# A change to a kernel

A Trainium2 kernel in Tile. Each change is traced through the code before it is run; then its result is given, and at the end why.

## The inputs

From the reference program:

~~~python
D_MODEL = 1024
BATCH = 1
SEQ = 1024
DEPTH = 2
GRID_W = 64
CTX_LEN = 256
Q_BLOCK = 128
ROPE_THETA = 10000.0
EPS = 1e-6
N_MOD = 6
MLA_HEADS = 8
MLA_NOPE = 64
MLA_ROPE = 32
MLA_V = 64
MLA_Q_RANK = 384
MLA_KV_RANK = 256
POOL_WINDOWS = (2, 4, 8, 16)
POOL_WIDTH = 512
POOL_GROUP = POOL_WIDTH // len(POOL_WINDOWS)
MIX0_IN = MLA_Q_RANK + MLA_KV_RANK + MLA_ROPE + POOL_WIDTH
MIX0_OUT = MLA_HEADS * MLA_V + POOL_WIDTH
GQA_HEADS = 8
GQA_KV_HEADS = 2
GQA_HEAD_DIM = 128
GQA_GROUP = GQA_HEADS // GQA_KV_HEADS
GQA_Q_W = GQA_HEADS * GQA_HEAD_DIM
GQA_KV_W = GQA_KV_HEADS * GQA_HEAD_DIM
D_FF = 2816
CONV_W = 3
N_EVEN = (DEPTH + 1) // 2
N_ODD = DEPTH // 2
kernel_name = 'hybrid_mla_pool_gqa_convffn_dit'
_drawn_inputs = setup_inputs
def setup_inputs(seed: int = 0) -> dict:
    key = jax.random.key(seed)
    ks = iter(jax.random.split(key, 32))
    D = D_MODEL
    def normal(shape, scale=1.0):
        return jax.random.normal(next(ks), shape, jnp.float32) * scale
    def gain(shape):
        return 1.0 + 0.05 * normal(shape)
    return {
        'x': normal((BATCH, SEQ, D)),
        'c': normal((BATCH, D)),
        'ctx': normal((BATCH, CTX_LEN, D)),
        'c_ctx': normal((D,)),
        'w_mod': normal((DEPTH, D, N_MOD * D), D ** -0.5),
        'b_mod': normal((DEPTH, N_MOD * D), 0.02),
        'mix0_w_in': normal((N_EVEN, D, MIX0_IN), D ** -0.5),
        'mla_g_q': gain((N_EVEN, MLA_Q_RANK)),
        'mla_w_uq': normal((N_EVEN, MLA_Q_RANK, MLA_HEADS * (MLA_NOPE + MLA_ROPE)), MLA_Q_RANK ** -0.5),
        'mla_g_kv': gain((N_EVEN, MLA_KV_RANK)),
        'mla_w_uk': normal((N_EVEN, MLA_KV_RANK, MLA_HEADS * MLA_NOPE), MLA_KV_RANK ** -0.5),
        'mla_w_uv': normal((N_EVEN, MLA_KV_RANK, MLA_HEADS * MLA_V), MLA_KV_RANK ** -0.5),
        'pool_w': normal((N_EVEN, len(POOL_WINDOWS), POOL_GROUP, POOL_GROUP), POOL_GROUP ** -0.5),
        'pool_scale': gain((N_EVEN, POOL_WIDTH)),
        'mix0_w_out': normal((N_EVEN, MIX0_OUT, D), MIX0_OUT ** -0.5),
        'gqa_w_in': normal((N_ODD, D, GQA_Q_W + 2 * GQA_KV_W), D ** -0.5),
        'gqa_g_q': gain((N_ODD, GQA_HEAD_DIM)),
        'gqa_g_k': gain((N_ODD, GQA_HEAD_DIM)),
        'gqa_w_out': normal((N_ODD, GQA_Q_W, D), GQA_Q_W ** -0.5),
        'ffn_w_up': normal((DEPTH, D, 2 * D_FF), D ** -0.5),
        'ffn_conv_w': normal((DEPTH, CONV_W, D_FF), CONV_W ** -0.5),
        'ffn_conv_b': normal((DEPTH, D_FF), 0.02),
        'ffn_w_down': normal((DEPTH, D_FF, D), D_FF ** -0.5),
        'g_final': gain((D,)),
    }
def setup_inputs(seed=0):
    import zlib
    import numpy as np
    out = dict(_drawn_inputs(seed))
    spreads = {}
    factors = {'ctx': 3.414,
     'mla_g_q': 8.0,
     'mla_g_kv': 5.288,
     'gqa_g_q': 8.0,
     'gqa_g_k': 8.0,
     'ffn_conv_b': 5.111}
    for name, (base, spread) in spreads.items():
        noise = np.random.default_rng([zlib.crc32(name.encode()), seed]).standard_normal(out[name].shape)
        drawn = base * np.exp(spread * noise) if base else spread * noise
        out[name] = __import__('jax').numpy.asarray(drawn.astype(out[name].dtype))
    for name, factor in factors.items():
        out[name] = (out[name] * factor).astype(out[name].dtype)
    return out
~~~

## The kernel

This version passes the check below. Parts that the changes do not touch are left out, as marked.

~~~python
from itertools import cycle, repeat
import numpy as np
import concourse.bass as bass
import concourse.tile as tile
from concourse import mybir
F32 = mybir.dt.float32
F32R = mybir.dt.float32r
BF16 = mybir.dt.bfloat16
AF = mybir.ActivationFunctionType
ALU = mybir.AluOpType
AX = mybir.AxisListType
PSUM = bass.MemoryType.PSUM
D = 1024
NLAT = 1024
NCTX = 256
T = NLAT + NCTX
# ... lines 17 to 22 left out
LATE = 2
# ... lines 24 to 27 left out
ENGINES = {mybir.EngineType.PE, mybir.EngineType.DVE, mybir.EngineType.Activation, mybir.EngineType.Pool}
CH = {0: (0, 512), 1: (512, 512), 2: (1024, 256)}
# ... lines 30 to 32 left out
def f32(ap):
    return ap.bitcast(F32)
def backbone(tc, a):
    nc = tc.nc
    V, S, P, PE, dma = nc.vector, nc.scalar, nc.gpsimd, nc.tensor, nc.sync
    live = []
    def pool(name, bufs, side, space=None):
        kw = {} if space is None else {"space": space}
        if space is None:
# ... lines 42 to 49 left out
    def mm3(out, pairs, first=True, last=True):
        n = 3 * len(pairs)
        i = 0
        for (wh, wl), (xh, xl) in pairs:
            for w, x in ((wh, xh), (wh, xl), (wl, xh)):
                PE.matmul(out, w, x, start=first and i == 0, stop=last and i == n - 1)
                i += 1
    cpool, _ = pool("const", 1, "left")
    ident = cpool.tile([128, 128], F32, name="ident")
    cols = cpool.tile([128, NCOL], F32, name="cols")
# ... lines 60 to 64 left out
    mods = [cpool.tile([128, 48, 2], F32, name=f"mod{l}") for l in (0, 1)]
    mod = {(l, w): mods[l][:, :, w] for l in (0, 1) for w in (0, 1)}
    V.memset(f32(ones), 1.0)
    V.memset(f32(sel), 0.0)
    V.memset(f32(sel[:, 112:128]), 1.0)
    V.memset(epst, EPS)
    wpool, _ = pool("w", 1, "left")
    def wload(src, n=1024, p=None, tag="w", bufs=2, halves=True):
# ... lines 73 to 79 stand in the diff
                return hi, lo
            def low(eng=V):
                eng.tensor_sub(lo[:, :n], raw[:, :n], f32(hi[:, :n]))
                return hi, lo
            if act:
                S.copy(hi[:, :n], raw[:, :n])
            else:
                P.tensor_scalar(out=hi[:, :n], in0=raw[:, :n], scalar1=1.0, scalar2=0.0, op0=ALU.mult, op1=ALU.add)
            return low if later else low()
        return split
    def small_split(hi, lo, src, n):
        def high(c):
            P.tensor_scalar(out=hi[:, c], in0=src[:, c], scalar1=1.0, scalar2=0.0, op0=ALU.mult, op1=ALU.add)
        def low(c):
            P.tensor_sub(lo[:, c], src[:, c], f32(hi[:, c]))
        return [lambda f=f, c=slice(o, min(o + 256, n)): f(c) for o in range(0, n, 256) for f in (high, low)]
# ... lines 96 to 99 left out
    class Tmp:
# ... lines 101 to 104 left out
        def __call__(self, tag, n, dt=F32):
# ... lines 106 to 108 left out
            if tag in self.turn:
                p = self.turn[tag].pop(0)
                self.turn[tag].append(p)
                bufs = bufs if p is self.p else 1
# ... lines 113 to 116 left out
    def newton(v, ss, n, width, tmp, dst):
        S.activation(v, ss, AF.Identity, scale=1.0 / width, bias=epst[:, 0:1])
        ln = tmp("y", n)
        S.activation(ln, v, AF.Ln)
        S.activation(dst, ln, AF.Exp, scale=-0.5)
        def rest():
            V.tensor_mul(ln, dst, dst)
            V.scalar_tensor_tensor(out=v, in0=ln, scalar=-0.5, in1=v, op0=ALU.mult, op1=ALU.mult)
            V.scalar_tensor_tensor(out=dst, in0=v, scalar=1.5, in1=dst, op0=ALU.add, op1=ALU.mult)
        return rest
    def add_squares(xs, n, tmp, eng=None, acc=None):
        for j, x in enumerate(xs):
            if acc is None:
                acc = tmp("x", n)
                S.activation(acc, x, AF.Square)
            else:
                sq = tmp("y", n)
                S.activation(sq, x, AF.Square)
                (eng or (V if j >= len(xs) - 2 else P)).tensor_add(acc, acc, sq)
        return acc
    def squares(xs, n, tmp, eng=None, acc=None):
        acc = add_squares(xs, n, tmp, eng, acc)
        hi, lo = tmp.pair(n)
        S.copy(hi, acc)
        V.tensor_sub(lo, acc, f32(hi))
        return acc, hi, lo
    def total(sq, n, psb):
        _, hi, lo = sq
        bank = psb("ss")[:, :n]
        PE.matmul(bank, ones, hi, start=True, stop=False)
        PE.matmul(bank, ones, lo, start=False, stop=True)
        return bank
    def rms_of(sq, n, width, tmp, psb, dst):
        newton(sq[0], total(sq, n, psb), n, width, tmp, dst)()
    def rms(xs, n, width, tmp, psb, dst):
        rms_of(squares(xs, n, tmp), n, width, tmp, psb, dst)
    def norm(xs, n, tmp, psb):
        r = tmp("r", n)
        rms(xs, n, D, tmp, psb, r)
        return r
    def modulate(xs, r, n, m, first, tmp, dsts):
        for k, (x, dst) in enumerate(zip(xs, dsts)):
            for f in modulate1(k, x, r, n, m, first, tmp, dst):
                f()
    def modulate1(k, x, r, n, m, first, tmp, dst, pool=True, tag=None):
        even = k % 2 == 0 or not pool
        hi, lo = dst
# ... lines 164 to 166 left out
        def scale():
            t.append(tmp(tag or ("y" if even else "z"), n))
            if even:
                V.scalar_tensor_tensor(out=t[0], in0=x, scalar=sc, in1=r, op0=ALU.mult, op1=ALU.mult)
            else:
                P.tensor_mul(t[0], x, r)
                P.tensor_scalar(out=t[0], in0=t[0], scalar1=sc, scalar2=sh, op0=ALU.mult, op1=ALU.add)
        def high():
            if even:
                S.activation(hi, t[0], AF.Identity, bias=sh)
            else:
                S.copy(hi, t[0])
        def low():
            if even:
                V.scalar_tensor_tensor(out=lo, in0=t[0], scalar=sh, in1=f32(hi), op0=ALU.add, op1=ALU.subtract)
            else:
                V.tensor_sub(lo, t[0], f32(hi))
        return scale, high, low
    rowp, _ = pool("row", 1, "left")
# ... lines 186 to 195 left out
    def load_silc(tile_of):
        sil = []
        for w in (0, 1):
            sil.append(tile_of(f"silc{w}"))
            dma.dma_start(sil[w], d_sil[w].partition_broadcast(128))
        return sil
    def mod_load(l, n, k, wm=None):
        if wm is None:
            wm = wpool.tile([128, D], F32, name="wm", tag="raw", bufs=2)
        dma.dma_start(wm, a["wmod"][l, n * 8 + k])
        return wm
    def mod_cols(l, n, k, whos, wm=None, spare="y"):
        i = n * 8 + k
        wm = wm or mod_load(l, n, k)
        for j, w in enumerate(whos):
# ... lines 211 to 214 left out
            V.tensor_tensor_reduce(
                out=out, in0=wm, in1=silc[w], op0=ALU.mult, op1=ALU.add,
                scale=1.0, scalar=bmod[:, l, i : i + 1], accum_out=mod[l, w][:, i : i + 1],
            )
            if n in (1, 4):
                P.tensor_scalar(out=mod[l, w][:, i : i + 1], in0=mod[l, w][:, i : i + 1], scalar1=1.0, scalar2=1.0, op0=ALU.mult, op1=ALU.add)
    cqp, close_cqp = pool("cqp", 1, "left")
    raws, low = {}, {}
    def low_tile(dt):
        return cqp.tile([128, 512], dt, name="low", tag="low", bufs=25)
    def raw_of(mt, c):
        c0, n = CH[c]
        if mt > 6:
            if (mt, "row") not in raws:
                raws[mt, "row"] = row(1, name="raw")
            return raws[mt, "row"][:, c0 : c0 + n]
        if (mt, c) not in raws:
# ... lines 232 to 236 left out
    def low_of(mts, c):
        if c < 2:
            for mt in mts:
                low[mt, c] = low_tile(F32R), low_tile(F32R)
        else:
            t = [low_tile(F32R).rearrange("p (i n) -> p i n", i=2) for _ in mts]
            low[mts[0], c], low[mts[1], c] = (t[0][:, 0], t[1][:, 0]), (t[0][:, 1], t[1][:, 1])
            if len(mts) > 2:
                low[mts[2], c] = t[2][:, 0], t[2][:, 1]
        return [low[mt, c] for mt in mts]
    hp, close_hp = pool("h0", 1, "left")
    def alloc_h(p, c, bufs):
        n = CH[c][1]
        if n == 512:
            return [tuple(p.tile([128, 512], F32R, name="h", tag="h", bufs=bufs) for _ in "hl") for _ in range(8)]
        res = []
        for _ in range(4):
            t = [p.tile([128, 2, 256], F32R, name="h", tag="h", bufs=bufs) for _ in "hl"]
# ... lines 255 to 258 left out
        return ps.tile([128, 512], F32, name=name, tag="b", bufs=8)
    xp, close_xp = pool("xin", 1, "right")
    tmp = Tmp(xp, x=2, y=2, z=2, hi=2, lo=2, r=2, mrow=1)
    xin, H = {}, {}
    win = {}
    order = [4, 5, 6, 7, 8, 9, 3, 2, 1, 0]
    def getw(i, **kw):
        if i < len(order) and order[i] not in win:
# ... lines 267 to 273 stand in the diff
            prow = prows[mt] = row(0, name="prow")
            V.memset(prow[:, 0:PADL], 0.0)
            V.memset(prow[:, PADL + NLAT : PADC], 0.0)
            V.memset(prow[:, PADC + NCTX : PADW], 0.0)
        c0, n = CH[c]
        if mt < 4:
            o = PADL + c0 if c < 2 else PADC
            S.copy(prows[mt][:, o : o + n], b)
# ... lines 282 to 290 stand in the diff
        evac(mt, c, mm_part(mt, c))
    def load_x(c):
        c0, n = CH[c]
        xin[c] = []
        for k in range(8):
            if k % 2 == 0:
                if c == 2:
                    t2 = xp.tile([128, 512], F32, name="xin", tag="xin", bufs=4)
                    dma.dma_start(t2, a["xc"][:, k : k + 2, :])
                elif c == 0 or k < 4:
                    t2 = row(k // 2 % 2, name="xin")
            if c == 1 and k > 3:
                xin[c].append(hp.tile([128, 512], F32, name="xin", tag="h", bufs=40))
                dma.dma_start(xin[c][k], a["xl"][k, :, c0 : c0 + n])
                continue
            t = t2[:, k % 2 * n : k % 2 * n + n]
            if c < 2:
                dma.dma_start(t, a["xl"][k, :, c0 : c0 + n])
            xin[c].append(t)
    def load_mod(n, half):
        res = []
        for k in range(8):
            res.append(hp.tile([128, 512], F32, name="wn", tag="h", bufs=40))
            dma.dma_start(res[-1], a["wmodn"][n, half, k])
        return res
    def mod_rows(ws):
        b = psb("mod")[:2]
        for k in range(8):
            PE.matmul(b, scol[:, k, :], ws[k], start=k == 0, stop=k == 7)
        t = tmp("mrow", 512)[:2]
        S.copy(t, b)
        return t
    def mod_turn(n, half, t, one):
        b = psb("turn")
        for m in range(4):
            PE.transpose(b[:, 2 * m : 2 * m + 2], t[:, m * 128 : m * 128 + 128], ident[:2, :2])
# ... lines 327 to 330 left out
    def scaled(c, r):
        for x in xin[c]:
            V.tensor_mul(x, x, r)
    def shifted(c, ks):
        n, m = CH[c][1], mod[0, c // 2]
        if c not in H:
            H[c] = alloc_h(hp, c, 40)
        for k in ks:
            x, (hi, lo) = xin[c][k], H[c][k]
            sh, sc = m[:, k : k + 1], m[:, 8 + k : 9 + k]
            t = tmp("z", n)
            S.activation(hi, x, AF.Identity, scale=sc, bias=sh)
            P.tensor_scalar(out=t, in0=x, scalar1=sc, scalar2=sh, op0=ALU.mult, op1=ALU.add)
# ... lines 344 to 348 left out
    dma.dma_start(scol, a["ccol"])
    srow = wpool.tile([128, 1024], F32, name="srow", tag="raw", bufs=2)[:2]
    dma.dma_start(srow, a["cvec"])
# ... lines 352 to 356 left out
    dma.dma_start(ident, a["ident"])
    dma.dma_start(bmod, a["bmod"])
    g10 = load_mod(1, 0)
    dma.dma_start(d_sil, srow)
# ... lines 361 to 367 left out
    scaled(0, r)
# ... lines 369 to 372 left out
    split(4)
    split(5)
# ... lines 375 to 377 left out
    for t, nm in ((cols, "cols"), (convw, "convw")):
        dma.dma_start(t, a[nm])
    def parts(mts, c, ks, banks):
        for k in ks:
            for mt in mts:
                if mt not in banks:
                    banks[mt] = psb()[:, : CH[c][1]]
                mm3(banks[mt], [(wk(win[mt], k), H[c][k])], first=k == 0, last=k == 7)
        if ks[-1] == 7:
            for mt in mts:
                evac(mt, c, banks[mt])
    t0 = mod_rows(g01)
    bk = {}
    parts((4, 5), 0, range(4), bk)
    mod_turn(0, 1, t0, 0.0)
    split(6)
# ... lines 394 to 399 left out
    parts((6,), 0, range(4), bk)
# ... lines 401 to 405 left out
    parts((4, 5, 6), 0, range(4, 6), bk)
    ss1 = total(sq1, 512, psb)
    scaled(2, r2)
    rest1 = newton(sq1[0], ss1, 512, D, tmp, r1)
    parts((4, 5, 6), 0, range(6, 8), bk)
# ... lines 411 to 413 left out
    scaled(1, r1)
    shifted(1, range(8))
    parts((4, 5, 6), 2, range(8), {})
    parts((4, 5, 6), 1, range(8), {})
# ... lines 418 to 421 left out
    tmp = Tmp(tp, x=3, y=2, hi=2, lo=2, r=1)
    edge = tp.tile([128, 4, 16], F32, name="edge")
    dma.dma_start(edge, a["edge"])
    rt = tp.tile([128, 2, NLAT], F32, name="rt")
    dma.dma_start(rt, a["rt"])
    d_qr = tc.dram_tile([4, 128, T], F32, name="d_qr")
    d_kr = tc.dram_tile([2, 32, T], F32, name="d_kr")
    d_po = tc.dram_tile([4, 2, 128, T], F32, name="d_po")
    jobs = [(0, n, k) for n in (2, 3) for k in range(8)]
    ph = tp.tile([128, 512], F32R, name="ph")
    pl = tp.tile([128, 512], F32R, name="pl")
    class LowRank:
        def __init__(self, mts, width, gcol, c):
            self.mts, self.width, self.gcol, self.c, self.n = mts, width, gcol, c, CH[c][1]
            self.xs = [raw_of(mt, c) for mt in mts]
            self.sq = squares(self.xs, self.n, tmp, V)
        def sum(self):
            self.ss = total(self.sq, self.n, psb)
# ... lines 440 to 453 stand in the diff
            cs, sn = rt[:rows, 0, c0 : c0 + n], rt[:rows, 1, c0 : c0 + n]
            res = []
            for x, y, op in ((e, o, ALU.subtract), (o, e, ALU.add)):
                r, r2 = tmp("x", n)[:rows], tmp("y", n)[:rows]
                V.tensor_mul(r, x, cs)
                V.tensor_mul(r2, y, sn)
                eng.tensor_tensor(out=r, in0=r, in1=r2, op=op)
                res.append(r)
        else:
            res = [e, o]
        def rest():
            ps = [[t[:rows] for t in tmp.pair(n)] for _ in res]
            for r, (hi, _) in zip(res, ps):
                S.copy(hi, r)
            for i, (r, (hi, lo)) in enumerate(zip(res, ps)):
                V.tensor_sub(lo, r, f32(hi))
                dma.dma_start(dst(i, 0), f32(hi[:keep]))
                dma.dma_start(dst(i, 1), f32(lo[:keep]))
        return rest
    class PoolOut:
        def __init__(self, g):
            self.g, self.x, self.b = g, {}, {}
        def parts(self, c):
            o = PADL + CH[c][0] if c < 2 else PADC
            x = prows[self.g][:, o : o + CH[c][1]]
            hi, lo = self.x[c] = tmp.pair(CH[c][1]) if c < 2 else (tmp("x", CH[c][1], F32R), tmp("y", CH[c][1], F32R))
            S.copy(hi, x)
            V.tensor_sub(lo, x, f32(hi))
        def product(self, c):
            self.b[c] = psb()[:, : CH[c][1]]
            mm3(self.b[c], [(wk((ph, pl), self.g), self.x[c])])
        def out(self, c):
            c0, n = CH[c]
            sc = cols[:, PSC + self.g : PSC + self.g + 1]
            hi, lo = tmp("x", n, F32R), tmp("y", n, F32R)
            S.activation(hi, self.b[c], AF.Identity, scale=sc)
            V.scalar_tensor_tensor(out=lo, in0=self.b[c], scalar=sc, in1=f32(hi), op0=ALU.mult, op1=ALU.subtract)
            dma.dma_start(d_po[self.g, 0, :, c0 : c0 + n], f32(hi))
            dma.dma_start(d_po[self.g, 1, :, c0 : c0 + n], f32(lo))
    wqk = {}
    def qk(j, bank):
        res = []
        for x, (src, k0, nk) in enumerate(((Q, 0, 3), (KV, 3, 2))):
            for c in (2, 0, 1):
                def piece(x=x, src=src, k0=k0, nk=nk, c=c):
                    c0, n = CH[c]
                    b = bank()[:, :n]
                    mm3(b, [(wk(wqk[j], k0 + k), low[src[k], c]) for k in range(nk)])
                    parts = []
# ... lines 503 to 518 stand in the diff
        prow = prows[mt]
        wd = WINDOWS[mt]
        cur, step = prow, 1
        while step < wd:
            h0 = 1 if step == 1 else step // 2
            nxt = row(1, name="psum")
            if step == 1:
                P.tensor_add(nxt[:, 1:PADW], prow[:, 0 : PADW - 1], prow[:, 1:PADW])
# ... lines 527 to 531 left out
        def rest():
            for s0, n in ((PADL, NLAT), (PADC, NCTX)):
                V.tensor_mul(cur[:, s0 : s0 + 8], cur[:, s0 : s0 + 8], edge[:, mt, 0:8])
                V.tensor_mul(cur[:, s0 + n - 8 : s0 + n], cur[:, s0 + n - 8 : s0 + n], edge[:, mt, 8:16])
                V.scalar_tensor_tensor(
                    out=prow[:, s0 : s0 + n], in0=cur[:, s0 : s0 + n], scalar=1.0 / wd, in1=prow[:, s0 : s0 + n],
                    op0=ALU.mult, op1=ALU.subtract,
                )
        return rest
    def mod_stream(n):
        b = [psb("mod")[:2] for _ in (0, 1)]
        ws = {}
        def load(k):
            if k < 8:
                ws[k] = wpool.tile([128, 1024], F32, name="wn", tag="raw", bufs=2)
                dma.dma_start(ws[k], a["wmodg"][n, k])
        def step(k):
            for h in (0, 1):
                PE.matmul(b[h], scol[:, k, :], ws[k][:, h * 512 : h * 512 + 512], start=k == 0, stop=k == 7)
            load(k + 1)
        def end():
            ts = []
            for h in (0, 1):
                ts.append(tmp("y", 512)[:2])
                S.copy(ts[h], b[h])
            return lambda: [mod_turn(2 + n, h, t, 0.0) for h, t in enumerate(ts)]
# ... lines 558 to 561 left out
    def bg():
        if loaded:
            loaded.pop(0)()
        if jobs:
            j = jobs.pop(0)
            wm = mod_load(*j, tp.tile([128, D], F32, name="wm", tag="wm", bufs=1))
            loaded.append(lambda: mod_cols(*j, (0, 1), wm))
    in_order = tc.manual_schedule(engines=ENGINES)
    in_order.__enter__()
    getw(3)
    split(7)
# ... lines 573 to 717 stand in the diff
    po[2].out(1)
    bg()
    close_hp()
    kqp, close_kqp = pool("kq", 1, "left")
    heads = {i: [[kqp.tile([128, T], F32R, name=f"{x}{i}{z}") for z in "hl"] for x in "qk"] for i in (2, 0, 1)}
    for _, k in heads.values():
# ... lines 724 to 750 stand in the diff
    po[0].out(1)
    in_order.__exit__(None, None, None)
    close_tp()
    close_modp()
    ap, close_ap = pool("att0", 1, "right")
    vt = [ap.tile([128, 8, 128], F32R, name=f"v{t}") for t in range(10)]
    d_al = tc.dram_tile([3, 128, T], F32, name="d_al")
    class Attn:
        def __init__(self, p, psp, half, prob):
            self.p, self.ps, self.half, self.prob = p, psp, half, prob
            self.now, self.exps, self.early, self.units, self.late, self.fill = 0, [], [], [], [], []
        def bank(self, tag="S"):
            return self.ps.tile([128, 512], F32, name=tag, tag=tag, bufs={"S": 4, "T": 3}[tag])
        def slot(self, scores=None):
# ... lines 765 to 769 left out
            if self.exps and self.exps[0][0] < self.now:
                _, n, f = self.exps.pop(0)
                f()
                if n < 512 and self.exps and self.exps[0][0] < self.now and self.exps[0][1] < 512:
                    self.exps.pop(0)[2]()
            for f in todo:
                f()
            first = self.units.pop(0)[1]() if self.units and self.units[0][0]() else None
            if len(self.late) >= LATE or (first is None and self.late):
                self.late.pop(0)()
            if first:
                self.late.append(first)
            if self.fill:
                self.fill.pop(0)()
# ... lines 784 to 786 left out
        def stage(self, qat, kh, kl, q0, lat, sc, *weigh):
            plan = [[(0, 0)], [(0, 512)], [(0, 1024), (1, 1024)], [(1, 0)], [(1, 512)]] if lat else [[(0, 1024), (1, 1024)]]
            rows = [self.Row(self, i, 3 if lat else 1, *sc(i)) for i in (0, 1)]
            if not lat:
                pc = wpool.tile([128, 1024], F32, name="pc", tag="raw", bufs=2)
                for i in (0, 1):
                    rows[i].p = pc[:, i * NCTX : i * NCTX + NCTX]
            for pieces in plan:
                def scores(pieces=pieces):
                    t = self.bank()
                    todo = []
                    for n, (i, kc) in enumerate(pieces):
                        o = t if len(pieces) == 1 else t[:, n * 256 : n * 256 + 256]
                        qh, ql = qat(q0 + i * 128)
                        ks = slice(kc, kc + o.shape[-1])
                        PE.matmul(o, qh, kh[:, ks], start=True, stop=False)
                        PE.matmul(o, qh, kl[:, ks], start=False, stop=False)
                        PE.matmul(o, ql, kh[:, ks], start=False, stop=True)
# ... lines 805 to 808 left out
        class Row:
            def __init__(self, at, i, n, scale, neg):
                self.at, self.i, self.n, self.scale, self.neg = at, i, n, scale, neg
                self.parts, self.ready = [], None
                self.mx = at.p.tile([128, 4], F32, name="mx", tag="mx", bufs=8)
                self.sm = at.p.tile([128, 4], F32, name="sm", tag="sm", bufs=8)
                self.p = None
            def piece(self, s, kc):
                mx, n, at = self.mx, self.n, self.at
                j = len(self.parts)
                self.parts.append((s, kc))
# ... lines 820 to 824 left out
                if isinstance(self.neg, float):
                    V.tensor_scalar(out=mx[:, 3:4], in0=mx[:, 0:1], scalar1=self.neg, scalar2=0.0, op0=ALU.mult, op1=ALU.add)
                else:
                    V.tensor_mul(mx[:, 3:4], mx[:, 0:1], self.neg)
                parts = self.parts if self.i == 0 else sorted(self.parts, key=lambda x: x[0].shape[-1])
                for j, (s, kc) in enumerate(parts):
                    at.exps.append((at.now, s.shape[-1], lambda s=s, kc=kc, j=j: self.exp(s, kc, j)))
            def exp(self, s, kc, j):
                if self.p is None:
                    self.p = self.at.prob()
                o = self.p[:, kc : kc + s.shape[-1]] if self.n > 1 else self.p
                S.activation(o, s, AF.Exp, scale=self.scale, bias=self.mx[:, 3:4], accum_out=self.sm[:, j : j + 1])
                if j == self.n - 1:
                    self.at.early.append(self.normalise)
            def normalise(self):
# ... lines 840 to 843 left out
                P.tensor_scalar(out=self.p, in0=self.p, scalar1=sm[:, 3:4], scalar2=1.0, op0=ALU.mult, op1=ALU.mult)
                self.ready = self.at.now
        def weigh(self, rows, kts, pv, done):
# ... lines 847 to 850 left out
            for u in range(0, n, 2):
                def first(u=u):
# ... lines 853 to 860 left out
                    def second():
                        if u == 0:
                            out.append(self.ps.tile([128, 256], F32, name="pv", tag="pv", bufs=1))
                        for j in (0, 1):
# ... lines 865 to 867 left out
                            for x, (st, mv) in enumerate(ops):
                                PE.matmul(out[0], st, mv, start=(u + j == 0 and x == 0), stop=(u + j == n - 1 and x == len(ops) - 1))
# ... lines 870 to 873 left out
    def vpart(t, bank):
        t0 = t % 4 * 128
        b = bank()
        mm3(b, [(tuple(x[:, t0 : t0 + 128] for x in low[KV[k], t // 4]), tuple(x[:, k * 512 : k * 512 + 512] for x in wv)) for k in range(2)])
        b4 = b.rearrange("p (h d) -> p h d", d=64)
        his = [vt[t][:, par::2, par * 64 : par * 64 + 64] for par in (0, 1)]
        for par in (0, 1):
            S.copy(his[par], b4[:, par::2, :])
# ... lines 882 to 889 left out
    ring = [row(0, name="p")] + [row(1, name="p") for _ in (0, 1)] + [ap.tile([128, T], F32, name=f"p{i}") for i in (0, 1)]
    def prob():
        ring.append(ring.pop(0))
        return ring[-1][:, :T]
    HB = 40
    class Ring:
        def __init__(self):
            self.pools = [(cqp, "low", 25)]
# ... lines 898 to 900 left out
        def tile(self, shape, dt, name, tag, bufs):
            p, tag, n = self.pools[next(self.turn[name])]
            return p.tile(shape, dt, name=name, tag=tag, bufs=n)
    at = Attn(ap, psS, lambda name: ap.tile([128, 512], F32R, name=name, tag=name, bufs=LATE + 1), prob)
# ... lines 905 to 907 left out
    at.fill += [lambda t=t: vpart(t, lambda: at.bank("T")) for t in range(NV, 10)]
    A = {}
    def operand(c, k):
        hi, lo = A[c][k]
        src = f32(lo) if k < 3 else al[:, CH[c][0] : CH[c][0] + CH[c][1]]
        if k < 3:
            dma.dma_start(src, d_al[k, :, CH[c][0] : CH[c][0] + CH[c][1]])
        return small_split(hi, lo, src, CH[c][1])
    def operands(c):
        c0, n = CH[c]
        A[c] = alloc_h(hp, c, HB)
        for k in range(4, 8):
            for z, t in enumerate(A[c][k]):
                dma.dma_start(f32(t), d_po[k - 4, z, :, c0 : c0 + n])
        return [f for k in range(3) for f in operand(c, k)]
    class Out:
# ... lines 924 to 930 left out
        def split(self, i, act=False, **kw):
            if i < len(self.jobs):
                self.w[i] = self.w[i](act, **kw)
        def some(self, i, c, bank, u, n):
            if u == 0:
                self.b[i, c] = bank()[:, : CH[c][1]]
# ... lines 937 to 940 left out
        def update(self, i, c):
            x, m, mt = xs_of(c)[self.jobs[i][1]], mod[self.l, 1 if c == 2 else 0], self.jobs[i][1]
            V.scalar_tensor_tensor(out=x, in0=self.b[i, c], scalar=m[:, 16 + mt : 17 + mt], in1=x, op0=ALU.mult, op1=ALU.add)
    hp = Ring()
    out0 = Out(0, a["wout0"], ((0, 2), (1,)), A, (4, 5, 6, 7, 0, 1, 2, 3))
    for h in range(8):
        j, i = h // 2, h % 2
        if i == 0:
            if j < 3:
                wqk[j + 1] = wload(a["wqk"][j + 1], 640)
                at.fill += [lambda: None] * 4
                wqk[j + 1] = wqk[j + 1](small=at.fill)
            else:
                out0.load(0)
# ... lines 955 to 961 stand in the diff
        def pv(t, h=h):
            return (vt[t][:, h, :],)
        def done(q0, last, i=i, j=j):
            def f(out):
                d0, s0 = i * 64, 64 - i * 64
                t = ap.tile([128, 256], F32, name="vo", tag="vo", bufs=1)
                S.copy(t, out)
                o = al[d0 : d0 + 64, q0 : q0 + 256]
                P.tensor_scalar(out=o, in0=t[s0 : s0 + 64, :], scalar1=1.0, scalar2=0.0, op0=ALU.mult, op1=ALU.add)
                P.tensor_add(o, o, t[d0 : d0 + 64, :])
                if last and i == 1 and j < 3:
                    dma.dma_start(d_al[j], al[:, :T])
                    if j == 2:
                        at.fill += operands(0) + operands(2)
                if i == 1 and j == 3 and q0 in (256, 1024):
                    at.fill[:0] = [lambda fs=operand(q0 // 512, 3): [f() for f in fs]]
            return f
        ks = tuple(x[0:96, :] for x in heads[h % 3][1])
        def qat(q, h=h):
            return tuple(x[0:96, q : q + 128] for x in heads[h % 3][0])
        for q0 in (0, 256, 1024, 512, 768):
            if q0 == 1024:
                at.stage(qat, *ks, q0, False, lambda i: (SC0, -SC0), (8, 9), pv, done(q0, False))
            else:
                at.stage(qat, *ks, q0, True, lambda i: (SC0, -SC0), range(10), pv, done(q0, q0 == 768))
    at.fill[:0] = [lambda i=i, c=c, u=u: out0.some(i, c, at.bank, u, 2) for i in (0, 1) for c in (0, 2) for u in (0, 2, 4, 6)]
    at.flush()
    while at.fill:
        at.fill.pop(0)()
# ... lines 991 to 993 left out
    xlp, _ = pool("x", 1, "left")
    xl = [xlp.tile([128, NLAT], F32, name=f"x{k}") for k in range(8)]
    hp2, _ = pool("h", 1, "left")
    xcp, close_xcp = pool("xc", 1, "left")
    xc = xcp.tile([128, 2048], F32, name="xc", tag="xc").rearrange("p (k n) -> p k n", k=8)
    for k in range(8):
        dma.dma_start(xl[k], a["xl"][k])
        if k == 0:
            dma.dma_start(xc, a["xc"])
# ... lines 1003 to 1006 left out
    def xs_of(c):
        c0, n = CH[c]
        return [xc[:, k, :] if c == 2 else xl[k][:, c0 : c0 + n] for k in range(8)]
# ... lines 1010 to 1012 left out
    def project(ws, groups, ops, l, first, ks):
# ... lines 1014 to 1018 left out
        for i, (g, mt) in enumerate(jobs):
            for q, c in enumerate(groups[g]):
                n = CH[c][1]
# ... lines 1022 to 1027 left out
                V.scalar_tensor_tensor(out=x, in0=b, scalar=m[:, 16 + mt : 17 + mt], in1=x, op0=ALU.mult, op1=ALU.add)
            yield g, mt
    np_, close_n = pool("nx", 1, "right")
    tmp = Tmp(np_, x=3, y=2, z=1, hi=1, lo=1)
    H = {}
    KS = (0, 2, 1, 4, 3, 6, 5, 7)
    class Norm:
        def __init__(self, l, c, first):
            self.c, self.n, self.first, self.i, self.fresh, self.late = c, CH[c][1], first, 0, {}, []
            self.m = mod[l, 1 if c == 2 else 0]
        def add(self, eng=None, tile_of=None, lag=False):
# ... lines 1039 to 1043 left out
            else:
                sq = (tile_of or tmp)("y", self.n)
                S.activation(sq, x, AF.Square)
                self.late.append(lambda e=eng or (V if self.i > 5 else P): e.tensor_add(self.acc, self.acc, sq))
# ... lines 1048 to 1050 left out
        def flush(self):
            while self.late:
                self.late.pop()()
        def split(self):
            self.flush()
            self.sq = (self.acc,) + tmp.pair(self.n)
            S.copy(self.sq[1], self.acc)
            V.tensor_sub(self.sq[2], self.acc, f32(self.sq[1]))
# ... lines 1059 to 1091 left out
        H[c] = alloc_h(hp, c, HB)
# ... lines 1093 to 1100 left out
    def wload_halves(src):
        raw = wpool.tile([128, 1024], F32, name="raw", tag="raw", bufs=2)
        dma.dma_start(raw, src)
        hi, lo = Halves(), Halves()
# ... lines 1105 to 1189 left out
                start(gate, upper, conv, mix, lambda: down(f), load, up, mods, lambda: dp.tile([128, D], F32, name="wm", tag="dnh", bufs=2), load_ahead, ahead)
# ... lines 1191 to 1330 left out
        for _ in range(5 - EXTRA):
# ... lines 1332 to 1385 left out
            v = vp.tile([128, 512], F32R, name=f"v1{t}", tag={4: "hi", 5: "lo", 6: "y", 7: "z"}.get(t, f"v{t}"))
# ... lines 1387 to 1395 left out
    k1 = [[row(g, F32R, f"k1{g}{h}") for h in "hl"] for g in (0, 1)]
    qtiles = {}
    def q_of(h, c):
        c0, n = CH[c]
# ... lines 1400 to 1410 left out
    def rope1(b, c, gcol, dst, n):
        c0 = CH[c][0]
        t = tmp("y", n)
        V.scalar_tensor_tensor(out=t, in0=b, scalar=cols[:, gcol : gcol + 1], in1=rc[:, c0 : c0 + n], op0=ALU.mult, op1=ALU.mult)
# ... lines 1415 to 1421 left out
    win = {8: wx["k"]}
# ... lines 1423 to 1428 left out
    def split(eng=P):
        i = wnext.pop(0)
        win[i] = win[i](True, True)(eng)
        getw()
    def product(mt, c, ks=range(8), b=None):
        if b is None:
            b = psb("qk")[:, : CH[c][1]]
        mm3(b, [(wk(win[mt], k), H[c][k]) for k in ks], first=ks[0] == 0, last=ks[-1] == 7)
        return b
    class Key:
# ... lines 1439 to 1449 left out
        def rest(self):
            c0, n = CH[self.c]
            t = self.t
            self.newton()
            if self.c < 2:
                V.tensor_mul(t, t, self.r)
            else:
                V.scalar_tensor_tensor(out=t, in0=self.b, scalar=cols[:, G1K : G1K + 1], in1=self.r, op0=ALU.mult, op1=ALU.mult)
            S.copy(k1[self.g][0][:, c0 : c0 + n], t)
        def end(self):
            c0, n = CH[self.c]
# ... lines 1461 to 1463 left out
    class Query:
# ... lines 1465 to 1482 left out
        def rest(self):
            if self.h % 4 == 3:
                self.newton()
# ... lines 1486 to 1489 left out
    def values(ts, ks, banks, bank=lambda: psb("v")):
# ... lines 1491 to 1511 left out
        P.tensor_scalar(out=y, in0=x, scalar1=-1.0, scalar2=1.0, op0=ALU.mult, op1=ALU.mult)
# ... lines 1513 to 1516 left out
    pending, old, later, due = [], None, [], 0
    def splits():
        nonlocal due
        for _ in range(due):
# ... lines 1521 to 1524 left out
        mt, c, b = pending.pop(0)
# ... lines 1526 to 1548 left out
    for now, (mt, c) in enumerate(jobs):
# ... lines 1550 to 1574 left out
        hi, lo = q0s[c]
# ... lines 1576 to 1588 left out
    at = Attn(ap, psS, half, lambda: ap.tile([128, T], F32, name="p", tag="p", bufs=5))
# ... lines 1590 to 1592 left out
    def qsplit(h):
# ... lines 1594 to 1596 left out
        def low(c):
            V.tensor_sub(qs[h][1][:, c], q_of(h, c.start // 512), f32(qs[h][0][:, c]))
# ... lines 1599 to 1607 left out
        for q0 in (0, 256, 512, 768):
# ... lines 1609 to 1639 left out
    def start1(gate, upper, conv, mix, down, load, up, mods, wm_tile, load_ahead, ahead):
# ... lines 1641 to 1644 left out
        for i in range(8):
            o.product(i)
            o.split(i + 1, True)
# ... lines 1648 to 1650 left out
        n0.split()
# ... lines 1652 to 1658 left out
        n0.rest()
# ... lines 1660 to 1671 left out
        n1.split()
# ... lines 1673 to 1678 left out
        n1.rest()
# ... lines 1680 to 1693 left out
    tmp = Tmp(np_, x=3, y=2, z=1, hi=2, lo=2, r=2)
    def finish1(gate, upper, conv, mix, down, product, spare):
# ... lines 1696 to 1707 left out
        class Piece:
            def __init__(self, c0, n):
                self.c0, self.n, self.acc, self.b, self.sqs, self.scaled = c0, n, tmp("x", n), {}, {}, set()
                self.c, self.o = c0 // 512, c0 % 512
                self.xs = [x[:, c0 : c0 + n] for x in xl]
# ... lines 1713 to 1716 left out
            def sq(self, d):
                self.sqs[d] = self.acc if d == 0 else spare("sq", self.n) if d % 2 else tmp("y", self.n)
                S.activation(self.sqs[d], self.xs[d], AF.Square)
            def add(self, d, eng):
                eng.tensor_add(self.acc, self.acc, self.sqs[d])
            def hi(self):
                self.hl = tmp.pair(self.n)
                S.copy(self.hl[0], self.acc)
# ... lines 1725 to 1727 left out
                self.ss = total((None,) + self.hl, self.n, psb)
            def root(self):
                self.r = tmp("r", self.n)
                self.newton = newton(self.acc, self.ss, self.n, D, tmp, self.r)
            def rest(self):
                self.newton()
            def pre(self, k):
                S.activation(self.xs[k], self.xs[k], AF.Copy, scale=cols[:, GFIN + k : GFIN + k + 1])
# ... lines 1736 to 1745 stand in the diff
        p, q, t = Piece(0, 512), Piece(512, 256), Piece(768, 256)
        p.prod(0)
        p.upd(0)
        p.sq(0)
        p.prod(1)
        p.upd(1)
        p.sq(1)
# ... lines 1753 to 1795 left out
        p.rest()
# ... lines 1797 to 1833 left out
        q.rest()
# ... lines 1835 to 1964 left out
~~~

## The check

Each version is built for the chip and then run in the instruction-level simulator with its race detector on. The run must end, and the outputs must be finite and agree with the reference within bounds. A version can fail by a data race, a semaphore race, a deadlock, NaN or inf, wrong values, a read of memory that it has not written, or a refusal by the build. The simulator fills memory that was never written with NaN and refuses most reads of bytes that still belong to an earlier tile. Tile gives a tile its slot at its first write; tiles of one tag take their slots in the order in which the code first writes them, while other ready work may be reordered; a deadlock over slots is found when the kernel is built.

## Change 1, to the kernel above

~~~diff
--- before.py
+++ after.py
@@ -73,7 +73,13 @@
         p = p or wpool
         raw = wpool.tile([128, 1024], F32, name="raw", tag="raw", bufs=2)
         dma.dma_start(raw[:, :n], src)
-        def split(act=False, later=False, small=None):
+        def split(act=False, later=False, small=None, packed=False):
+            if packed:
+                w = p.tile([128, 1024], F32R, name="w", tag=tag + "h", bufs=bufs)
+                src3, w3 = (x.rearrange("p (k n) -> p k n", n=128) for x in (raw, w))
+                S.copy(w3[:, :, 0:64], src3[:, :, 0:64])
+                V.tensor_sub(w3[:, :, 64:128], src3[:, :, 0:64], f32(w3[:, :, 0:64]))
+                return w
             hi, lo = [p.tile([128, 1024], F32R, name=f"w{z}", tag=tag + z if halves else tag, bufs=bufs) for z in "hl"]
             if small is not None:
                 small += small_split(hi, lo, raw, n)
@@ -267,7 +273,7 @@
             win[order[i]] = wload(a["win0"][order[i]], **kw)
     def split(mt):
         if mt in win and callable(win[mt]):
-            win[mt] = win[mt](mt not in (4, 5, 6))
+            win[mt] = win[mt](mt not in (4, 5, 6), packed=mt == 9)
     prows = {}
     def evac(mt, c, b):
         if mt < 4 and mt not in prows:
@@ -282,9 +288,17 @@
         elif mt < 9:
             S.copy(raw_of(mt, c), b)
         else:
-            return rope_eo(b[0:32], b[32:64], c, lambda i, z: d_kr[z, 16 * i : 16 * i + 16, c0 : c0 + n], 32, 16)
+            t = tmp("x", n)[:64]
+            S.copy(t, b[64:128])
+            V.tensor_add(t, t, b[0:64])
+            return rope_eo(t[0:32], t[32:64], c, lambda i, z: d_kr[z, 16 * i : 16 * i + 16, c0 : c0 + n], 32, 16)
     def mm_part(mt, c):
         b = psb()[:, : CH[c][1]]
+        if mt == 9:
+            for k in range(8):
+                for z, x in enumerate(H[c][k]):
+                    PE.matmul(b, win[mt][:, k * 128 : k * 128 + 128], x, start=k == z == 0, stop=k == 7 and z == 1)
+            return b
         mm3(b, [(wk(win[mt], k), H[c][k]) for k in range(8)])
         return b
     def part(mt, c):
@@ -440,14 +454,16 @@
         def root(self):
             self.r = tmp("r", self.n)
             self.rest = newton(self.sq[0], self.ss, self.n, self.width, tmp, self.r)
-        def apply(self):
-            self.rest()
-            parts = low_of(self.mts, self.c)
-            for i, (x, (hi, lo)) in enumerate(zip(self.xs, parts)):
-                V.scalar_tensor_tensor(out=x, in0=x, scalar=cols[:, self.gcol + i : self.gcol + i + 1], in1=self.r, op0=ALU.mult, op1=ALU.mult)
-                S.copy(hi, x)
-            for x, (hi, lo) in zip(self.xs, parts):
-                V.tensor_sub(lo, x, f32(hi))
+        def scale(self, i):
+            if i == 0:
+                self.rest()
+                self.parts = low_of(self.mts, self.c)
+            x = self.xs[i]
+            V.scalar_tensor_tensor(out=x, in0=x, scalar=cols[:, self.gcol + i : self.gcol + i + 1], in1=self.r, op0=ALU.mult, op1=ALU.mult)
+            S.copy(self.parts[i][0], x)
+        def low(self, i):
+            hi, lo = self.parts[i]
+            V.tensor_sub(lo, self.xs[i], f32(hi))
     def rope_eo(e, o, c, dst, rows, keep, eng=P):
         c0, n = CH[c]
         if c < 2:
@@ -503,16 +519,18 @@
                     for i in (0, 1):
                         hi, lo = [t[0:64, c0 : c0 + n] for t in heads[(2 * j + i) % 3][x]]
                         parts.append((b[i * 64 : i * 64 + 64, :], hi, lo))
-                    for r, hi, _ in parts:
-                        S.copy(hi, r)
-                    for r, hi, lo in parts:
-                        V.tensor_sub(lo, r, f32(hi))
-                    if x == 0 and c == 2:
-                        for i in (0, 1):
-                            h = 2 * j + i
-                            for z, t in enumerate(heads[h % 3][x]):
-                                dma.dma_start(f32(t[64:80, :]), d_qr[z, h * 16 : h * 16 + 16, :])
-                                dma.dma_start(f32(t[80:96, :]), d_qr[2 + z, h * 16 : h * 16 + 16, :])
+                    def rest():
+                        for r, hi, _ in parts:
+                            S.copy(hi, r)
+                        for r, hi, lo in parts:
+                            V.tensor_sub(lo, r, f32(hi))
+                        if x == 0 and c == 2:
+                            for i in (0, 1):
+                                h = 2 * j + i
+                                for z, t in enumerate(heads[h % 3][x]):
+                                    dma.dma_start(f32(t[64:80, :]), d_qr[z, h * 16 : h * 16 + 16, :])
+                                    dma.dma_start(f32(t[80:96, :]), d_qr[2 + z, h * 16 : h * 16 + 16, :])
+                    return rest
                 res.append(piece)
         return res
     def window(mt):
@@ -573,145 +591,182 @@
     getw(4)
     k0 = LowRank(KV, 256, GKV, 0)
     k2 = LowRank(KV, 256, GKV, 2)
-    part(7, 0)
+    b7_0 = mm_part(7, 0)
+    evac(7, 0, b7_0)
     split(8)
     getw(5)
-    b = mm_part(7, 2)
+    b7_2 = mm_part(7, 2)
     k0.sum()
     k2.sum()
     k0.root()
-    evac(7, 2, b)
+    evac(7, 2, b7_2)
     k1 = LowRank(KV, 256, GKV, 1)
-    b = mm_part(7, 1)
-    k0.apply()
+    b7_1 = mm_part(7, 1)
+    k0.scale(0)
+    k0.scale(1)
+    k0.low(0)
+    k0.low(1)
     k2.root()
     bg()
-    k2.apply()
-    evac(7, 1, b)
+    k2.scale(0)
+    k2.scale(1)
+    k2.low(0)
+    k2.low(1)
+    evac(7, 1, b7_1)
     praw = wpool.tile([128, 1024], F32, name="raw", tag="raw", bufs=2)
     dma.dma_start(praw[:, :512], a["pw"])
-    part(8, 0)
+    b8_0 = mm_part(8, 0)
+    evac(8, 0, b8_0)
     k1.sum()
     k1.root()
     split(9)
     q0 = LowRank(Q, 384, GQ, 0)
-    part(8, 2)
-    k1.apply()
+    b8_2 = mm_part(8, 2)
+    evac(8, 2, b8_2)
+    k1.scale(0)
+    k1.scale(1)
+    k1.low(0)
+    k1.low(1)
     q2 = LowRank(Q, 384, GQ, 2)
-    b = mm_part(8, 1)
+    b8_1 = mm_part(8, 1)
     getw(6)
-    evac(8, 1, b)
+    evac(8, 1, b8_1)
     S.copy(ph, praw[:, :512])
     V.tensor_sub(pl, praw[:, :512], f32(ph))
-    b0 = mm_part(9, 0)
+    b9_0 = mm_part(9, 0)
     q0.sum()
     q2.sum()
     q0.root()
     q1 = LowRank(Q, 384, GQ, 1)
     split(3)
-    b2 = mm_part(9, 2)
-    q0.apply()
+    b9_2 = mm_part(9, 2)
+    q0.scale(0)
+    q0.scale(1)
+    q0.scale(2)
+    q0.low(0)
+    q0.low(1)
+    q0.low(2)
     q2.root()
     getw(7)
-    b1 = mm_part(9, 1)
-    q2.apply()
+    b9_1 = mm_part(9, 1)
+    q2.scale(0)
+    q2.scale(1)
+    q2.scale(2)
+    q2.low(0)
+    q2.low(1)
+    q2.low(2)
     q1.sum()
     q1.root()
-    f0 = evac(9, 0, b0)
+    f0 = evac(9, 0, b9_0)
     stream = mod_stream(0)
     def steps(n=1):
         for _ in range(n):
             stream.pop(0)()
-    fs = {}
+    es, fs = {}, {}
     def eo(c):
         c0, n = CH[c]
         xs = [low[mt, c] for mt in Q]
         e, o = psb()[:, :n], psb()[:, :n]
         mm3(e, [(wk(weo, k), xs[k]) for k in range(3)])
         mm3(o, [(wk(weo, 3 + k), xs[k]) for k in range(3)])
-        fs[c] = rope_eo(e, o, c, lambda i, z: d_qr[2 * i + z, :, c0 : c0 + n], 128, 128, V)
+        es[c] = e, o
+    def ro(c):
+        c0, n = CH[c]
+        fs[c] = rope_eo(*es[c], c, lambda i, z: d_qr[2 * i + z, :, c0 : c0 + n], 128, 128, V)
     po = {g: PoolOut(g) for g in range(4)}
-    b = mm_part(3, 0)
-    q1.apply()
-    f2 = evac(9, 2, b2)
+    b3_0 = mm_part(3, 0)
+    q1.scale(0)
+    q1.scale(1)
+    q1.scale(2)
+    q1.low(0)
+    q1.low(1)
+    q1.low(2)
+    f2 = evac(9, 2, b9_2)
     f0()
     split(2)
-    evac(3, 0, b)
-    b = mm_part(3, 2)
+    evac(3, 0, b3_0)
+    b3_2 = mm_part(3, 2)
     steps()
     f2()
-    f1 = evac(9, 1, b1)
-    evac(3, 2, b)
-    b = mm_part(3, 1)
+    f1 = evac(9, 1, b9_1)
+    evac(3, 2, b3_2)
+    b3_1 = mm_part(3, 1)
     f1()
-    evac(3, 1, b)
+    evac(3, 1, b3_1)
     w3 = window(3)
     steps()
     weo = wload(a["weo"], 768)
     bg()
     bg()
-    part(2, 0)
+    b2_0 = mm_part(2, 0)
+    evac(2, 0, b2_0)
     steps()
     weo = weo(True)
     bg()
-    part(2, 2)
+    b2_2 = mm_part(2, 2)
+    evac(2, 2, b2_2)
     steps()
-    part(2, 1)
+    b2_1 = mm_part(2, 1)
+    evac(2, 1, b2_1)
     getw(8)
     w3()
     w2 = window(2)
     steps()
     eo(0)
+    ro(0)
     split(1)
     bg()
     eo(2)
+    ro(2)
     fs[0]()
     steps()
     po[3].parts(0)
     eo(1)
+    ro(1)
     fs[2]()
     steps()
     fs[1]()
     po[3].parts(2)
     getw(9)
-    b = mm_part(1, 0)
+    b1_0 = mm_part(1, 0)
     po[3].parts(1)
     bg()
-    evac(1, 0, b)
+    evac(1, 0, b1_0)
     steps()
-    b = mm_part(1, 2)
+    b1_2 = mm_part(1, 2)
     po[3].product(0)
     po[3].product(2)
-    evac(1, 2, b)
+    evac(1, 2, b1_2)
     split(0)
     turn = stream.pop(0)()
-    b = mm_part(1, 1)
+    b1_1 = mm_part(1, 1)
     w2()
     po[3].product(1)
     po[3].out(0)
     po[3].out(2)
     wqk[0] = wload(a["wqk"][0], 640)
-    evac(1, 1, b)
+    evac(1, 1, b1_1)
     w1 = window(1)
     turn()
-    for c in (0, 2, 1):
-        po[2].parts(c)
-    b = mm_part(0, 0)
+    po[2].parts(0)
+    po[2].parts(2)
+    po[2].parts(1)
+    b0_0 = mm_part(0, 0)
     po[3].out(1)
-    evac(0, 0, b)
+    evac(0, 0, b0_0)
     bg()
-    b = mm_part(0, 2)
+    b0_2 = mm_part(0, 2)
     po[2].product(0)
     po[2].product(2)
-    evac(0, 2, b)
+    evac(0, 2, b0_2)
     wqk[0] = wqk[0](True)
     wv = wload(a["wuv"])
     po[2].out(0)
     po[2].out(2)
-    b = mm_part(0, 1)
+    b0_1 = mm_part(0, 1)
     po[2].product(1)
     w1()
-    evac(0, 1, b)
+    evac(0, 1, b0_1)
     w0 = window(0)
     po[1].parts(0)
     po[1].parts(2)
@@ -724,27 +779,33 @@
         for z in (0, 1):
             dma.dma_start(f32(k[z][64:96, :]), d_kr[z])
     fill = qk(0, psb)
-    fill.pop(0)()
+    g0 = fill.pop(0)()
+    g0()
     po[1].parts(1)
-    fill.pop(0)()
+    g1 = fill.pop(0)()
+    g1()
     wv = wv(True)
     po[1].product(0)
     po[1].product(2)
-    fill.pop(0)()
+    g2 = fill.pop(0)()
+    g2()
     w0()
     po[1].product(1)
     po[1].out(0)
     po[1].out(2)
-    fill.pop(0)()
+    g3 = fill.pop(0)()
+    g3()
     po[0].parts(0)
     po[0].parts(2)
     po[1].out(1)
-    fill.pop(0)()
+    g4 = fill.pop(0)()
+    g4()
     bg()
     po[0].parts(1)
     po[0].product(0)
     po[0].product(2)
-    fill.pop(0)()
+    g5 = fill.pop(0)()
+    g5()
     po[0].out(0)
     po[0].product(1)
     po[0].out(2)
@@ -955,7 +1016,7 @@
                 at.fill += [lambda: None] * 4
                 out0.split(0, small=at.fill)
         elif j < 3:
-            at.fill += qk(j + 1, lambda: at.bank("T"))
+            at.fill += [lambda f=f: f()() for f in qk(j + 1, lambda: at.bank("T"))]
         else:
             out0.load(1)
             out0.split(1, small=at.fill)
@@ -1736,10 +1797,10 @@
                 self.scaled.add(k)
             def out(self, k, eng):
                 x = self.xs[k]
-                if eng is P:
-                    if k not in self.scaled:
-                        self.pre(k)
-                    P.tensor_mul(x, x, self.r)
+                if eng is P and k not in self.scaled:
+                    self.pre(k)
+                if k in self.scaled:
+                    eng.tensor_mul(x, x, self.r)
                 else:
                     V.scalar_tensor_tensor(out=x, in0=x, scalar=cols[:, GFIN + k : GFIN + k + 1], in1=self.r, op0=ALU.mult, op1=ALU.mult)
                 dma.dma_start(a["y"][k, :, self.c0 : self.c0 + self.n], x)
~~~

### Trace

1. Hunks in order.
- `wload.split` gains `packed`: one `w` tile on tag `wh`, hi in columns 0:64 and lo in 64:128 of each 128-column block.
- `split(mt)` passes `packed=mt == 9`.
- `evac` for `mt == 9` takes a new `tmp("x", n)`, adds the two halves of the bank, and gives SBUF slices to `rope_eo`.
- `mm_part` for 9 issues two matmuls per k into one bank.
- `LowRank.apply` becomes `scale(i)` and `low(i)`.
- `qk` pieces return `rest`.
- The manual schedule is unrolled with named banks; `eo` is split into `eo` and `ro`.
- `fill.pop(0)()` becomes two calls; `at.fill` wraps the pieces in `f()()`.
- `Piece.out` chooses by `self.scaled`.

2. Packed weights. `raw` is [128,1024] and `n` is 1024 by default, so all eight 128-column blocks are loaded. `S.copy(w3[:, :, 0:64], src3[:, :, 0:64])` writes hi, then `V.tensor_sub(w3[:, :, 64:128], ...)` writes raw minus hi. For k=0, 3 and 7 the matmul reads columns 0:128, 384:512 and 896:1024, all written. Is any `wk(win[9], k)` left that would index a tuple? `mm_part` returns before `mm3` for 9, and `parts` is called with 4, 5 and 6 only. Tag `wh` keeps its allocation per weight and `wl` has one fewer, so neither rotation tightens.

3. Product arithmetic. Rows 0:64 get hi times (xh+xl), rows 64:128 get lo times (xh+xl). `start=k == z == 0` is true only for k=0, z=0; `stop` is true only for k=7, z=1. The bank starts once and accumulates 16 matmuls. The sum of the halves contains the three former products plus lo·xl, so the values are sound.

4. New evacuation operands. `S.copy(t, b[64:128])` has PSUM input at 64 and SBUF output at 0. `V.tensor_add(t, t, b[0:64])` takes one PSUM input and one SBUF input, which the Trainium skill's PSUM page permits (at most one tensor input from PSUM).

5. Operands inside `rope_eo`. Formerly `o` was `b[32:64]` in PSUM. Now `o = t[32:64]` is in SBUF at partition 32, and `cs = rt[:rows, 0, ...]` starts at partition 0. For c=0, `V.tensor_mul(r2, y, sn)` in the first trip has y = o at 32 and sn at 0: two SBUF tensor inputs in different quadrants. The Trainium skill, in its VectorE page on two Vector instructions with no wait between them, says the compiler back end refuses `tensor_tensor` with such inputs and that the chip can hang. Tile handles the hang by making later Vector instructions wait, so instruction construction and scheduling need not object. A refusal at the back end remains a candidate; it would follow Tile's own scheduling.

6. Slots of tag `x`. How many does `rope_eo` hold now? `tmp = Tmp(tp, x=3, y=2, hi=2, lo=2, r=1)` gives three. The calls for c=0 in the new code are `t` in `evac`, then r in trip one, then r in trip two. Who else holds an `x` slot then? The printed order before `f0` is:
- `q0 = LowRank(Q, 384, GQ, 0)`, then `q2`, then `q1`; each takes an `acc` of tag `x` in `add_squares`.
- `q0.scale(0)` and `q2.scale(0)` run `self.rest()`, so both of their accumulators are finished before `f0`.
- `q1.sum()`, `q1.root()` come just before `f0 = evac(9, 0, b9_0)`, but `q1.scale(0)` comes after `b3_0 = mm_part(3, 0)`, later than `f0`.
`newton(self.sq[0], ...)` uses the accumulator as `v`, and its `rest` reads and writes `v`: `V.scalar_tensor_tensor(out=v, in0=ln, ..., in1=v, ...)`, then `in0=v`. So q1's accumulator lives until the Vector work of `q1.scale(0)`.

7. Run the slots at `f0`. Call them A, B, C.
- q1's accumulator holds A.
- `t` is first written by `S.copy(t, b[64:128])`: B.
- Trip one, (e, o, subtract): r is first written by `V.tensor_mul(r, x, cs)`: C.
- Trip two, (o, e, add): r is first written by `V.tensor_mul(r, o, cs)` and needs a fourth slot.
Can A be free? Its last users are Vector instructions of `q1.scale(0)`, later in Vector's program order. Can B be free? This very instruction reads `t[32:64]`, and the next, `V.tensor_mul(r2, e, sn)`, reads `t[0:32]`. Can C be free? Trip one's r is in `res` and is read by `rest`, i.e. by `f0()`, whose `S.copy(hi, r)` and `V.tensor_sub` come after `f2 = evac(9, 2, b9_2)`.

8. Could the scheduler escape by running q1's rest first? The section is under `in_order = tc.manual_schedule(engines=ENGINES)`, with PE, DVE, Activation and Pool in `ENGINES`; it opens before `getw(3)` and ends after `po[0].out(1)`. Vector is thus in the set kept in written order, as the name `in_order` says. The blocked multiply sits ahead of q1's rest on Vector. Even freeing B would need the blocked instruction itself.

9. Could `x` have more slots? `Tmp.__call__` has a `turn` table that can send a tag to other pools. Its setting is in left-out lines; the printed constructor call for this `tmp` passes only counts, and the printed code of this section sets no `turn`. In the old code the same point held q1's accumulator and two r tiles, exactly three, which agrees with `x=3`: c=2 took no `x` since `res = [e, o]`, and the next pair came with `f1`, after q1's rest and `f0()`. The added `t` is the fourth.

10. `LowRank` split. `scale(0)` runs rest and allocates parts, the others use them; `low` follows all scales. For widths 2 and 3 the calls are 0,1 and 0,1,2, in the old order. `low_of` is called once per object. This closes.

11. `qk` pieces. `rest` captures `parts`, `x`, `c` per call of `piece`, whose arguments are bound as defaults; each `g0()` follows its own pop immediately, and `lambda f=f: f()()` binds f. The DMA of rotary rows stays behind `x == 0 and c == 2`. Order is unchanged.

12. `eo`/`ro` and the named banks. `es[c]` is set by `eo(c)` and read by the adjacent `ro(c)`, so bank lifetimes are those of before. `Piece.out`: with k in `scaled`, x already carries the gain column from `pre`, so multiplying by `self.r` alone is right; otherwise the Vector path applies both.

13. Weighing. Two faults stand: the mixed-quadrant multiply of step 5, a back-end matter, and the fourth `x` tile of step 7. The slot cycle is met in Tile's scheduling, before any back-end pass, and is certain with Vector in order: trip two's r waits on q1's accumulator, trip one's r or `t`, each held by a later instruction. The forecast is a deadlock over slots found at the build, with a refusal for operand partitions as the alternative.

Verdict before the run: it deadlocks (chance of passing: 4 in 100).

### Result

The version deadlocked.

~~~text
DeadlockException: Deadlock detected!
Tile wm_1449 (needed by I-1450, InstDMACopy from kernel.py::211) is waiting for a slot of tag 'wm' (without tag= or offset=, a tile's tag is its name) of pool 'ta' (bufs=1); all of that tag's slots are held by wm_982.
Tile x_1263 (needed by I-1265, InstTensorTensor from kernel.py::474) is waiting for a slot of tag 'x' (without tag= or offset=, a tile's tag is its name) of pool 'ta' (bufs=3); all of that tag's slots are held by x_1157, x_1255, x_1258.
Tile raw_1444 (needed by I-1445, InstDMACopy from kernel.py::75) is waiting for a slot of tag 'raw' (without tag= or offset=, a tile's tag is its name) of pool 'w' (bufs=2); all of that tag's slots are held by raw_1213, wn_1442.
If the tiles on a line above must be live at the same time, raise bufs= for their tag or give some of them another tag.
  line 2022, in kernel: nc = build(arrays)
  line 2016, in build: with tile.TileContext(nc) as tc:
~~~

## Why change 1 failed

Another version passed the same check. Against the failing version:

~~~diff
--- before.py
+++ after.py
@@ -288,7 +288,7 @@
         elif mt < 9:
             S.copy(raw_of(mt, c), b)
         else:
-            t = tmp("x", n)[:64]
+            t = tmp("hi", n)[:64]
             S.copy(t, b[64:128])
             V.tensor_add(t, t, b[0:64])
             return rope_eo(t[0:32], t[32:64], c, lambda i, z: d_kr[z, 16 * i : 16 * i + 16, c0 : c0 + n], 32, 16)
~~~

A tile keeps its slot until its last use, and `Tmp(tp, x=3, ...)` gives tag `x` three slots, which the message's `bufs=3` confirms. At `f0 = evac(9, 0, b9_0)` they fill as follows.
- `x_1157` is likely q1's accumulator, which `newton`'s `rest` still uses in the later `q1.scale(0)`.
- `x_1255` is likely the new `t = tmp("x", n)[:64]`.
- `x_1258` is likely trip one's `r` in `rope_eo`, still read by the later `f0()`.

Trip two's `r`, `x_1263`, is first written by `V.tensor_mul(r, x, cs)`, I-1265, and needs a fourth. That multiply itself reads `t[32:64]`, and the other holders end in Vector work behind it; `in_order` keeps Vector in written order. The cycle cannot open.

The `wm` and `raw` lines are likely consequences: their holders are released by work queued behind this stop.

In the passing kernel `e` and `o` were PSUM slices, so the count was accumulator plus two `r`, exactly three.

The repair puts `t` on tag `hi`, so `x` is back to three: a cure. At `f0` the `hi` tile of q1's pair has been read by `q1.sum()`. For c=2, `t` is held through `f2()` while `f0()` takes two `hi` tiles; with `hi=2` the second of those can take the slot of the first once the first one's `V.tensor_sub` and DMA, which do not wait for the second, are done.

On a chip. The build stops while the instructions are being ordered, so no program exists and nothing reaches a chip.

The trace in hindsight. Step 7 decided it: accumulator, `t`, trip one's `r`, and a fourth tile wanted by trip two, matching the three holders and the waiting tile of the message. Step 8 closed the escape with the in-order Vector queue. Step 9 leaned on left-out `turn` lines; the message settles it with bufs=3 for tag `x` of pool `ta`.

The second fault, step 5's `V.tensor_mul(r2, y, sn)` with SBUF inputs at partitions 32 and 0, is still in the passing version, where only the tag of `t` differs. That version passed the check, so the check does not refuse it; the back-end refusal the Trainium skill describes stays unshown by these runs.

To carry over. When a change copies PSUM values into a new temporary on an existing tag under an in-order schedule, count that tag's live tiles at each later first write, including accumulators and results held by deferred closures.
